# A change to a kernel

A Trainium2 kernel in Tile. Each change is traced through the code before it is run; then its result is given, and at the end why.

## The inputs

From the reference program:

~~~python
D_MODEL = 1024
BATCH = 1
SEQ = 1024
DEPTH = 1
DEC_BATCH = 8
DEC_SEQ = 4
PAST_LEN = 4096
PAGE_SIZE = 128
ATTN_WIDTH = D_MODEL // 2
HEAD_DIM = 64
N_HEADS = ATTN_WIDTH // HEAD_DIM
N_KV_HEADS = 2
GROUP = N_HEADS // N_KV_HEADS
KV_WIDTH = N_KV_HEADS * HEAD_DIM
WINDOW = 128
POOL_WIDTH = D_MODEL - ATTN_WIDTH
POOL_WINDOWS = (2, 4, 8, 16)
N_POOL_GROUPS = len(POOL_WINDOWS)
POOL_GROUP_WIDTH = POOL_WIDTH // N_POOL_GROUPS
POOL_STATE = max(POOL_WINDOWS) - 1
IN_WIDTH = ATTN_WIDTH + 2 * KV_WIDTH + POOL_WIDTH
MIX_WIDTH = ATTN_WIDTH + POOL_WIDTH
D_FF = ((8 * D_MODEL + 3 * 256 - 1) // (3 * 256)) * 256
PLE_DIM = 256
EPS = 1e-6
kernel_name = "hymba_pool_swa_sink_decoder_step"
_drawn_inputs = setup_inputs
def setup_inputs(seed: int = 0) -> dict:
    key = jax.random.key(seed)
    ks = jax.random.split(key, 24)
    f32 = jnp.float32
    def nrm(k, shape, scale):
        return jax.random.normal(k, shape, f32) * scale
    def gain(k, shape):
        return 1.0 + 0.1 * jax.random.normal(k, shape, f32)
    return {
        "x_prompt": nrm(ks[0], (BATCH, SEQ, D_MODEL), 1.0),
        "x_sample": nrm(ks[1], (DEC_BATCH, DEC_SEQ, D_MODEL), 1.0),
        "p_prompt": nrm(ks[2], (DEPTH, BATCH, SEQ, PLE_DIM), 1.0),
        "p_sample": nrm(ks[3], (DEPTH, DEC_BATCH, DEC_SEQ, PLE_DIM), 1.0),
        "cache_k": nrm(ks[4], (DEPTH, DEC_BATCH, WINDOW, N_KV_HEADS, HEAD_DIM), 1.0),
        "cache_v": nrm(ks[5], (DEPTH, DEC_BATCH, WINDOW, N_KV_HEADS, HEAD_DIM), 1.0),
        "state_pool": nrm(ks[6], (DEPTH, DEC_BATCH, POOL_STATE, POOL_WIDTH), 1.0),
        "norm_mix_pre": gain(ks[7], (DEPTH, D_MODEL)),
        "norm_mix_post": gain(ks[8], (DEPTH, D_MODEL)),
        "norm_ffn_pre": gain(ks[9], (DEPTH, D_MODEL)),
        "norm_ffn_post": gain(ks[10], (DEPTH, D_MODEL)),
        "w_in": nrm(ks[11], (DEPTH, D_MODEL, IN_WIDTH), D_MODEL ** -0.5),
        "w_out": nrm(ks[12], (DEPTH, MIX_WIDTH, D_MODEL), MIX_WIDTH ** -0.5),
        "attn_sinks": nrm(ks[13], (DEPTH, N_HEADS), 0.5),
        "w_pool": nrm(ks[14], (DEPTH, N_POOL_GROUPS, POOL_GROUP_WIDTH, POOL_GROUP_WIDTH), POOL_GROUP_WIDTH ** -0.5),
        "pool_scale": gain(ks[15], (DEPTH, POOL_WIDTH)),
        "w_gate": nrm(ks[16], (DEPTH, D_MODEL, D_FF), D_MODEL ** -0.5),
        "w_up": nrm(ks[17], (DEPTH, D_MODEL, D_FF), D_MODEL ** -0.5),
        "w_down": nrm(ks[18], (DEPTH, D_FF, D_MODEL), D_FF ** -0.5),
        "w_ple": nrm(ks[19], (DEPTH, PLE_DIM, D_MODEL), PLE_DIM ** -0.5),
        "w_ple_gate": nrm(ks[20], (DEPTH, D_MODEL, D_MODEL), D_MODEL ** -0.5),
    }
def setup_inputs(seed=0):
    import zlib
    import numpy as np
    out = dict(_drawn_inputs(seed))
    spreads = {}
    factors = {'attn_sinks': 8.0}
    for name, (base, spread) in spreads.items():
        noise = np.random.default_rng([zlib.crc32(name.encode()), seed]).standard_normal(out[name].shape)
        drawn = base * np.exp(spread * noise) if base else spread * noise
        out[name] = __import__('jax').numpy.asarray(drawn.astype(out[name].dtype))
    for name, factor in factors.items():
        out[name] = (out[name] * factor).astype(out[name].dtype)
    return out
~~~

## The kernel

This version passes the check below. Parts that the changes do not touch are left out, as marked.

~~~python
from contextlib import ExitStack
import numpy as np
import concourse.bass as bass
import concourse.tile as tile
from concourse import mybir
from concourse._compat import with_exitstack
from concourse.masks import make_identity
F32 = mybir.dt.float32
F32R = mybir.dt.float32r
AF = mybir.ActivationFunctionType
ALU = mybir.AluOpType
AX = mybir.AxisListType
P = 128
D = 1024
KC = D // P
SEQ = 1024
NDEC, DSEQ = 8, 4
T = SEQ + NDEC * DSEQ
G = 3
N = T // G
NS = (N,) * G
OFF = tuple(N * g for g in range(G + 1))
NX = N
TB = 3
WIN = 128
NB = SEQ // WIN
PW = (2, 4, 8, 16)
PST = 15
FFC = 22
SLAB = 2
NSLAB = FFC // SLAB
AHEAD = 5
LOOK = 4
PLE = 256
EPS = 1e-6
NEG = -1.0e30
UPRE = 16
UEXT = PST + DSEQ
ULEN = UPRE + SEQ + NDEC * UEXT
W_PAIRS = 4
W_RAW = 3
WARM = 8
A_SLOTS = 28
# ... lines 44 to 75 left out
):
    nc = tc.nc
    te, ve, se, ge = nc.tensor, nc.vector, nc.scalar, nc.gpsimd
    cpool = ctx.enter_context(tc.tile_pool(name="cpool", bufs=1))
    wpool = ctx.enter_context(tc.tile_pool(name="wpool", bufs=1))
    apool = ctx.enter_context(tc.tile_pool(name="apool", bufs=1))
    spool = ctx.enter_context(tc.tile_pool(name="spool", bufs=2))
    psum = ctx.enter_context(tc.tile_pool(name="psum", bufs=8, space=bass.MemoryType.PSUM))
    dpool = ctx.enter_context(tc.tile_pool(name="dpool", bufs=1, space=bass.MemoryType.DRAM))
    cnt = [0]
    def nm(s):
        cnt[0] += 1
        return f"{s}{cnt[0]}"
    def act_tile(shape, dt=F32, s="a"):
        return apool.tile(shape, dt, tag="a", bufs=A_SLOTS, name=nm(s))
    def half(g, dt=F32, s="h"):
        return act_tile([P, 4, NS[g]], dt, s)
    pinned = [False]
    def mt(out, src):
        ins = te.transpose(out, src, ident)
        if pinned[0]:
            tc.keep_in_program_order(ins)
    def mm(*args, **kw):
        ins = te.matmul(*args, **kw)
        if pinned[0]:
            tc.keep_in_program_order(ins)
    def bank():
        return psum.tile([P, 512], F32, tag="b", name=nm("b"))
    def tmp(n, s="t", dt=F32):
        return spool.tile([P, n], dt, tag="tmp", bufs=6, name=nm(s), padded_shape=[P, NX])
    def const(shape, src=None, s="c", dt=F32):
        t = cpool.tile(shape, dt, name=nm(s))
        if src is not None:
            nc.scalar.dma_start(t, src)
        return t
    gn = const([P, 4, KC], gains)
    psc, skp, skd = const([P, 4]), const([P, 8]), const([P, 2])
    ident = const([P, P])
    make_identity(nc, ident)
    ones = const([P, P])
    ge.memset(ones, 1.0)
    ones_r = const([P, P], dt=F32R)
    ge.tensor_copy(ones_r, ones)
# ... lines 119 to 121 left out
    fixed = [False]
    def fix(ins):
        if fixed[0]:
            tc.keep_in_program_order(ins)
    def split(hi, lo, src):
        fix(se.copy(hi, src))
        fix(ve.tensor_tensor(lo, src, hi.bitcast(F32), op=ALU.subtract))
    raws, pairs = {}, {}
    def w_load(j):
        if j >= len(plan) or j in raws:
            return
        src, shape = plan[j]
        t = wpool.tile(shape, F32, tag="wr", bufs=W_RAW, name=nm("wr"))
        nc.sync.dma_start(t, src)
        raws[j] = t
    def w_tile(shape, s):
        return wpool.tile(shape, F32R, tag="wp", bufs=2 * W_PAIRS, name=nm(s))
    def w_split(j, home=None):
        if j >= len(plan) or j in pairs:
            return
        w_load(j)
        shape = plan[j][1]
        hi, lo = (home(shape, F32R) if home else w_tile(shape, s) for s in ("wh", "wl"))
        split(hi, lo, raws[j])
        pairs[j] = (hi, lo)
    def weights(j, ahead=W_PAIRS - 1):
        for i in range(j, j + ahead + 1):
            w_split(i)
            w_load(i + 1)
        return pairs[j]
    def add_plan(src, shape):
        plan.append((src, shape))
        return len(plan) - 1
    U0 = [add_plan(w_in[6 + c], [P, KC, P]) for c in range(4)]
    WK = add_plan(w_in[0], [P, KC, P])
    WV = add_plan(w_in[1], [P, KC, P])
    WQ = [add_plan(w_in[2 + c], [P, KC, P]) for c in range(4)]
    WOP = [add_plan(w_out_a[1, j], [P, 4, 256]) for j in range(2)]
    WOA, WO = [], []
    for _ in range(2):
        WOA.append([add_plan(w_out_a[0, j], [P, 4, 256]) for j in range(2)])
        WO.append([None] * 4 + [add_plan(w_out_b[m], [P, KC, P]) for m in range(4)])
    WALK = [(s, (2,)) for s in range(AHEAD)]
    WALK += [(s, (0, 1, 2)) for s in range(AHEAD, NSLAB)]
    WALK += [(s, (0, 1)) for s in range(AHEAD)]
    ITEMS = []
    def item(kind, *js):
        ITEMS.append((kind, js))
        return len(ITEMS) - 1
    def direct_item(src, shape):
        return item("direct", add_plan(src, shape))
    WGU, WD = [], []
    for s, gs in WALK:
        pairs_of = []
        for i in range(SLAB):
            c = SLAB * s + i
            jg = direct_item(w_gu[c, 0], [P, KC, P])
            if 0 not in gs:
                ju = direct_item(w_gu[c, 1], [P, KC, P])
            if i == 0 and WD:
                last_s = WALK[len(WD) - 1][0]
                WD[-1] = [direct_item(w_dn[last_s, j], [P, SLAB, 512]) for j in range(2)]
            if 0 in gs:
                ju = direct_item(w_gu[c, 1], [P, KC, P])
            js = item("sums", ITEMS[jg][1][0], ITEMS[ju][1][0]) if 0 in gs else None
            pairs_of.append((jg, ju, js))
        WGU.append(pairs_of)
        WD.append(None)
    WPE = [[], []]
    def plan_ple(n, m):
        wp = direct_item(w_ple[m // 4], [P, 2, 512]) if m % 4 == 0 else WPE[n][-1][0]
        WPE[n].append((wp, direct_item(w_pg[m], [P, KC, P])))
    FIRST = 1
    for m in range(FIRST):
        plan_ple(0, m)
    WD[-1] = [direct_item(w_dn[WALK[-1][0], j], [P, SLAB, 512]) for j in range(2)]
    for m in range(FIRST, KC):
        plan_ple(0, m)
    PAIRS = ((1, 0), (3, 2), (5, 4), (7, 6))
    W1 = {a: WPE[0][a] if a == KC - 1 else None for a, _ in PAIRS}
    wp1 = WPE[0][-1][0]
    wp0 = None
    for a in (5, 3, 1):
        if a == 3:
            wp0 = item("home", add_plan(w_ple[0], [P, 2, 512]))
        W1[a] = (wp0 if a < 4 else wp1), direct_item(w_pg[a], [P, KC, P])
    W2 = {}
    for a, b in PAIRS:
        ja = ITEMS[W1[a][1]][1][0] if a == 1 else add_plan(w_pg[a], [P, KC, P])
        jb = add_plan(w_pg[b], [P, KC, P])
        if a == 5:
            wp0 = item("home", add_plan(w_ple[1], [P, 2, 512]))
        W2[a] = wp0, item("half", jb), item("sums", ja, jb)
    made = {}
    def need(k, ahead=LOOK):
        for i in range(len(made), min(k + ahead + 1, len(ITEMS))):
            kind, js = ITEMS[i]
            if kind in ("direct", "home"):
                w_split(js[0], act_tile if kind == "home" else None)
                made[i] = pairs[js[0]]
            elif kind == "half":
                w_load(js[0])
                t = w_tile([P, KC, P], "w2")
                made[i] = t[:, 0:4, :], t[:, 4:8, :]
                split(*made[i], raws[js[0]][:, 4:8, :])
            else:
                for j in js:
                    w_load(j)
                made[i] = w_sums(*(raws[j] for j in js))
            for kind, js in ITEMS[i + 1 : i + 3]:
                for j in js:
                    w_load(j)
        return made[k]
    def gemm(ps, ops, start=True, stop=True):
        last = len(ops) - 1
        for i, (wh, wl, xh, xl) in enumerate(ops):
            mm(ps, wh, xh, start=start and i == 0, stop=False)
            mm(ps, wh, xl, start=False, stop=False)
            mm(ps, wl, xh, start=False, stop=stop and i == last)
    def ops8(w, xs):
        wh, wl = w
        return [
            (wh[:, k, :], wl[:, k, :], xs[k // 4][0][:, k % 4, :], xs[k // 4][1][:, k % 4, :])
            for k in range(KC)
        ]
    ordered = [True]
    def order(ins):
        if ordered[0]:
            tc.keep_in_program_order(ins)
    def rstd_steps(acc, wait=14, even=False):
        n = acc.shape[1]
        at = (0, P, n - P)
        sm = bank()
        for i, lo in enumerate(at + at[2:] * even):
            mm(sm[:, i : i + 1], acc[:, lo : lo + P], ones[:, 0:1], start=True, stop=True)
        sd = spool.tile([P, TB], F32, tag="sd", name=nm("sd"))
        se.activation(sd, sm[:, :TB], AF.Sqrt, bias=epst, scale=1.0 / D)
        ve.reciprocal(sd, sd)
        hl = spool.tile([P, 2, TB], F32R, tag="hl", name=nm("hl"))
        ve.tensor_copy(hl[:, 0], sd)
        ve.tensor_tensor(hl[:, 1], sd, hl[:, 0].bitcast(F32), op=ALU.subtract)
        dg = spool.tile([P, 2, 3 * P], F32R, tag="dg", name=nm("dg"))[:, :, :n]
        f = hl.bitcast(F32)
        rest = n - 2 * P
        dg1 = lambda: ve.tensor_tensor(
            dg[:, :, : 2 * P].rearrange("p h (i k) -> p h i k", k=P),
            ident.unsqueeze(1).unsqueeze(1).to_broadcast([P, 2, 2, P]),
            f[:, :, 0:2].unsqueeze(3).to_broadcast([P, 2, 2, P]),
            op=ALU.mult,
        )
        dg2 = lambda: ve.tensor_tensor(
            dg[:, :, 2 * P :],
            ident[:, P - rest :].unsqueeze(1).to_broadcast([P, 2, rest]),
            f[:, :, 2:3].to_broadcast([P, 2, rest]),
            op=ALU.mult,
        )
        order(dg1())
        order(dg2())
        yield 6, wait
        ps = bank()
        for h in range(2):
            mm(ps[:, :n], ones_r, dg[:, h], start=h == 0, stop=h == 1)
        return ps[:, :n]
    def acc_tile(g):
        return spool.tile([P, NS[g]], F32, tag=f"acc{g}", bufs=1, name=nm("acc"))
    def sum_halves(sqs, g):
        a, b = sqs
        add = ve.tensor_tensor(a, a, b, op=ALU.add)
        if g == 1:
            order(add)
        ve.tensor_tensor(a[:, 0:2, :], a[:, 0:2, :], a[:, 2:4, :], op=ALU.add)
        acc = acc_tile(g)
        ve.tensor_tensor(acc, a[:, 0, :], a[:, 1, :], op=ALU.add)
        return acc
    def bc4(r):
        return r.unsqueeze(1).to_broadcast([P, 4, r.shape[1]])
    def load(dst, src):
        tc.keep_in_program_order(nc.sync.dma_start(dst, src))
    tc.keep_in_program_order(se.activation(const([P, 1]), epst, AF.Sqrt))
    warm = bank()
    for _ in range(WARM):
        te.matmul(warm[:, :P], ones, ones, start=True, stop=True)
    xr = {}
    def x_load(g, h, n=1):
        xr[g, h] = half(g, s="xr")
        for c in range(0, 4, 4 // n):
            cs = slice(c, c + 4 // n)
            k = slice(4 * h + c, 4 * h + c + 4 // n)
            load(xr[g, h][:, cs, :], x[:, k, OFF[g] : OFF[g + 1]])
    xs, acc1, r1 = [[None] * 2 for _ in range(G)], [None] * G, [None] * G
    def x_operand(g, h, behind=False):
        t = xr[g, h]
        hi, lo = half(g, F32R), half(g, F32R)
        for c in range(4):
            gc = gn[:, 0, 4 * h + c : 4 * h + c + 1]
            fix(se.activation(hi[:, c, :], t[:, c, :], AF.Identity, scale=gc))
            ins = ve.scalar_tensor_tensor(
                lo[:, c, :], t[:, c, :], gc, hi[:, c, :].bitcast(F32), op0=ALU.mult, op1=ALU.subtract
            )
            (order if behind else fix)(ins)
        xs[g][h] = hi, lo
    def x_squares(g):
        sqs = [xr[g, h] for h in range(2)]
        for t in sqs:
            fix(se.activation(t, t, AF.Square))
        acc1[g] = sum_halves(sqs, g)
    def u_load(c, h):
        j = U0[c]
        if h == 0:
            shape = plan[j][1]
            raws[j] = act_tile(shape) if c == 3 else wpool.tile(shape, F32, tag="wr", bufs=W_RAW, name=nm("wr"))
        load(raws[j][:, 4 * h : 4 * h + 4, :], plan[j][0][:, 4 * h : 4 * h + 4, :])
    def u_split(c, h):
        j = U0[c]
        if h == 0:
            pairs[j] = w_tile(plan[j][1], "wh"), w_tile(plan[j][1], "wl")
        split(*(t[:, 4 * h : 4 * h + 4, :] for t in pairs[j]), raws[j][:, 4 * h : 4 * h + 4, :])
# ... lines 339 to 365 left out
    for dst, src in ((psc, pscale), (skp, sink_p), (skd, sink_d)):
        load(dst, src)
    wpl = wpool.tile([P, 4, P], F32, tag="wr", bufs=W_RAW, name="wpl")
    nc.sync.dma_start(wpl, w_pool)
    mixp, mixa = [None] * G, [None] * G
    def mix_tiles(g):
        return half(g, F32R, "mh"), half(g, F32R, "ml")
# ... lines 373 to 381 left out
    def toks(a, g):
        lo, hi = UPRE + OFF[g], UPRE + min(SEQ, OFF[g + 1])
        parts = [(a[:, lo:hi], slice(0, hi - lo))]
        if hi - lo < NS[g]:
            d = a[:, UPRE + SEQ : ULEN].rearrange("p (b t) -> p b t", t=UEXT)
            parts.append((d[:, :, PST:], slice(hi - lo, NS[g])))
        return parts
    def like(a, v):
        return a.rearrange("p (b t) -> p b t", t=DSEQ) if len(v.shape) == 3 else a
# ... lines 391 to 395 left out
    def u_decode(c):
        return us[c][:, UPRE + SEQ : ULEN].rearrange("p (b t) -> p b t", t=UEXT)
    def u_prod(c, g, h):
        if h == 0:
            ups[c, g] = bank()
        ps = ups[c, g][:, : NS[g]]
        wh, wl = pairs[U0[c]]
        xh, xl = xs[g][h]
        for k in range(4):
            mm(ps, wh[:, 4 * h + k, :], xh[:, k, :], start=h == 0 and k == 0, stop=False)
            mm(ps, wh[:, 4 * h + k, :], xl[:, k, :], start=False, stop=False)
        for k in range(4):
            mm(ps, wl[:, 4 * h + k, :], xh[:, k, :], start=False, stop=h == 1 and k == 3)
    def u_evict(c, g):
        for v, cols in toks(us[c], g):
            ve.tensor_tensor(v, like(ups[c, g][:, cols], v), like(r1[g][:, cols], v), op=ALU.mult)
    def u_norm(steps, g):
        try:
            next(steps)
        except StopIteration as e:
            se.copy(acc1[g], e.value)
            r1[g] = acc1[g]
# ... lines 418 to 425 left out
    x_operand(2, 0, behind=True)
# ... lines 427 to 478 left out
    def u_mix(c):
        for g in range(G):
            ps = bank()
            hi, lo = mixp[g][0][:, c, :], mixp[g][1][:, c, :]
            gemm(ps[:, : NS[g]], [(wplh[:, c, :], wpll[:, c, :], hi, lo)])
            gc = psc[:, c : c + 1]
            se.activation(hi, ps[:, : NS[g]], AF.Identity, scale=gc)
            ve.scalar_tensor_tensor(lo, ps[:, : NS[g]], gc, hi.bitcast(F32), op0=ALU.mult, op1=ALU.subtract)
# ... lines 487 to 506 left out
    QS = P + DSEQ
# ... lines 508 to 520 left out
        ps = bank()
# ... lines 522 to 529 left out
    ps = bank()
# ... lines 531 to 534 left out
        at = lo_tok
# ... lines 536 to 546 left out
    def softmax(t, nh, scale, sk, nsk):
        mx = spool.tile([P, nh], F32, tag="mx", name=nm("mx"))
        ve.tensor_reduce(mx, t, axis=AX.X, op=ALU.max)
        nmx = spool.tile([P, nh], F32, tag="nmx", name=nm("nmx"))
        ve.scalar_tensor_tensor(nmx, mx, -scale, nsk, op0=ALU.mult, op1=ALU.min)
        es = spool.tile([P, nh], F32, tag="es", name=nm("es"))
        ve.tensor_tensor(es, sk, nmx, op=ALU.add)
        se.activation(es, es, AF.Exp)
        sm = spool.tile([P, nh], F32, tag="sm", name=nm("sm"))
# ... lines 556 to 559 left out
        ve.tensor_tensor(sm, sm, es, op=ALU.add)
        ve.reciprocal(sm, sm)
        nk = t.shape[2]
        ge.tensor_tensor(t, t, sm.unsqueeze(2).to_broadcast([P, nh, nk]), op=ALU.mult)
    def m4(i, n=4):
        return am[:, i, :].unsqueeze(1).to_broadcast([P, n, WIN])
    def v4(a):
        return a.rearrange("p (c k) -> p c k", k=WIN)
# ... lines 568 to 570 left out
        first = (b - w + 1) * WIN
# ... lines 572 to 622 left out
        for cols, hs in heads:
            for o, qs in zip(os2, halves):
                mm(o[cols, :256], vmix[:, b, cols], ptx[:, hs, qs], start=True, stop=False)
        for kv, (cols, hs) in enumerate(heads):
# ... lines 627 to 634 left out
    NK = WIN + NDEC * DSEQ
# ... lines 636 to 639 left out
    def dscores():
        t = act_tile([P, 2, NK])
        kvs = [(kv, slice(64 * kv, 64 * kv + 64), bank()) for kv in range(2)]
        for b in range(NDEC):
            for _, rows, ps in kvs:
                mm(ps[:, :WIN], qm[rows, b * P : (b + 1) * P], ckt[rows, b, :], start=b == 0, stop=b == NDEC - 1)
        for _, rows, ps in kvs:
            mm(ps[:, WIN:NK], qd[rows], kT[rows, SEQ:], start=True, stop=True)
        for kv, _, ps in kvs:
            ve.tensor_tensor(t[:, kv, :], ps[:, :NK], dmt[:, kv, :], op=ALU.add)
        softmax(t, 2, 0.125, skd, nskd)
        return t
    def dturned(t):
        pt = act_tile([P, 4, P])
        ps = bank()
        for kv in range(2):
            mt(ps[:, kv * P : (kv + 1) * P], t[:, kv, :WIN])
            mt(ps[: NDEC * DSEQ, (2 + kv) * P : (3 + kv) * P], t[:, kv, WIN:])
        two = ps.rearrange("p (k r) -> p k r", r=P)
        ve.tensor_copy(pt[:, 0:2, :], two[:, 0:2, :])
        ve.tensor_copy(pt[: NDEC * DSEQ, 2:4, :], two[: NDEC * DSEQ, 2:4, :])
        return pt
    def dvalues(pt, o):
        heads = [slice(64 * kv, 64 * kv + 64) for kv in range(2)]
        for kv, cols in enumerate(heads):
# ... lines 665 to 675 left out
    def out_pool(m, g):
        wh, wl = weights(WOP[m // 2], 1)
        cols = slice((m % 2) * P, (m % 2 + 1) * P)
        ps = bank()
        hi, lo = mixp[g]
        gemm(ps[:, : NS[g]], [(wh[:, k, cols], wl[:, k, cols], hi[:, k, :], lo[:, k, :]) for k in range(4)])
        se.copy(ys[g][0][:, m, :], ps[:, : NS[g]])
    acc = [acc_tile(g) for g in range(G)]
    def squares_into(acc_g, src, first):
        if first:
            se.activation(acc_g, src, AF.Square)
        else:
            sq = tmp(src.shape[-1], "sq")
            se.activation(sq, src, AF.Square)
            ve.tensor_tensor(acc_g, acc_g, sq, op=ALU.add)
    def out_attn(m, g):
        wh, wl = weights(WOA[g != 2][m // 2], 1)
        cols = slice((m % 2) * P, (m % 2 + 1) * P)
        ps = bank()
        hi, lo = mixa[g]
        gemm(ps[:, : NS[g]], [(wh[:, k, cols], wl[:, k, cols], hi[:, k, :], lo[:, k, :]) for k in range(4)])
        yv = ys[g][0][:, m, :]
        ve.tensor_tensor(yv, yv, ps[:, : NS[g]], op=ALU.add)
        squares_into(acc[g], yv, m == 0)
        se.activation(yv, yv, AF.Identity, scale=gn[:, 1, m : m + 1])
    def out_proj(m, g):
        w = weights(WO[g != 2][m], 0)
        ps = bank()
        if ys[g][1] is None:
            ys[g][1] = half(g, s="y")
        gemm(ps[:, : NS[g]], ops8(w, [mixa[g], mixp[g]]))
        se.activation(ys[g][1][:, m - 4, :], ps[:, : NS[g]], AF.Identity, scale=gn[:, 1, m : m + 1])
        squares_into(acc[g], ps[:, : NS[g]], False)
    fill = [(out_pool, m, g) for m in range(4) for g in (2, 0, 1)]
    fill += [(out_attn, m, 2) for m in range(4)] + [(out_proj, m, 2) for m in range(4, KC)]
    def filler(n):
        for _ in range(n):
            if fill:
                f, *at = fill.pop(0)
                f(*at)
# ... lines 716 to 749 left out
    x1d = [[dpool.tile([P, 4, NS[g]], F32, name=nm("x1d")) for _ in range(2)] for g in range(G)]
    fs = [None, None, []]
    now, dve = [0.0], [0.0]
    chains = []
    share = [0.6]
    def turn(n):
        now[0] += n
        for ch in [ch for ch in chains if ch[2]] or list(chains):
            while ch in chains and ch[1] <= now[0]:
                try:
                    load, wait = next(ch[0])
                except StopIteration:
                    chains.remove(ch)
                    break
                dve[0] = max(dve[0], now[0]) + load / share[0]
                ch[1] = dve[0] + wait
    def chain(steps, wait=0, alone=False):
        chains.append([steps, now[0] + wait, alone])
    def finish(ch_list):
        for ch in ch_list:
            for _ in ch[0]:
                pass
            chains.remove(ch)
    def ffn_steps(g):
        r = yield from rstd_steps(acc[g])
        for yh, xh in zip(ys[g], x1[g]):
            ve.tensor_tensor(yh, yh, bc4(r), op=ALU.mult)
            ve.tensor_tensor(xh, xh, yh, op=ALU.add)
            se.activation(yh, xh, AF.Square)
            yield 20, 0
        yield 0, 13
        acc2 = sum_halves(ys[g], g)
        yield 20, 6
        r = yield from rstd_steps(acc2, even=g == 1)
        for h in range(2):
            nc.sync.dma_start(x1d[g][h], x1[g][h])
            for c in range(4):
                k = 4 * h + c
                ve.scalar_tensor_tensor(
                    ys[g][h][:, c, :], x1[g][h][:, c, :], gn[:, 2, k : k + 1], r, op0=ALU.mult, op1=ALU.mult
                )
            yield 14, 0
            if (g, h) == (1, 0):
                t_sum("T1")
                yield 20, 0
            else:
                op = f_operand(ys[g][h], g)
                yield 10, 0
                if g == 2:
                    fs[2].append(op)
                else:
                    f7[f"B{h + 1}{g + 1}"] = op
        if g == 1:
            for name in ("T3", "T2", "T4"):
                t_sum(name)
                yield 20, 0
    def f_operand(src, g):
        hi, lo = half(g, F32R, "fh"), half(g, F32R, "fl")
        split(hi, lo, src)
        return hi, lo
    f7 = {}
    def t_sum(name):
        (b11, b21), (b12, b22) = ys[0], ys[1]
        out, a, b = {
            "T1": (b11, b12, b11),
            "T3": (b12, b22, b12),
            "T2": (b22, b22, b11),
            "T4": (b21, b21, b22),
        }[name]
        ve.tensor_tensor(out, a, b, op=ALU.subtract)
        f7[name] = f_operand(out, 0)
    pinned[0] = True
    chain(ffn_steps(2), 8, alone=True)
# ... lines 823 to 826 left out
    for m in range(4, KC):
        weights(WO[1][m], 0)
    for m in range(4, KC):
        out_proj(m, 0)
        turn(24)
    chain(ffn_steps(0), 19)
    for m in range(4, KC):
        out_proj(m, 1)
        need(0, m - 4)
        turn(24)
    chain(ffn_steps(1), 19)
    finish(chains[:-2])
    share[0] = 0.45
    hid = [None] * G
    new_hid = [None] * G
    def hid_put(g, slot, ht):
        split(new_hid[g][:, slot, :], new_hid[g][:, SLAB + slot, :], ht)
    def w_sums(a1, a2):
        a11, a12, a21, a22 = a1[:, 0:4, :], a1[:, 4:8, :], a2[:, 0:4, :], a2[:, 4:8, :]
        for out, a, b, op in (
            (a22, a21, a22, ALU.add),
            (a21, a11, a21, ALU.subtract),
            (a11, a22, a11, ALU.subtract),
            (a12, a12, a11, ALU.subtract),
        ):
            ge.tensor_tensor(out, a, b, op=op)
        two = []
        for src in (a1, a2):
            hl = w_tile([P, KC, P], "sh"), w_tile([P, KC, P], "sl")
            split(*hl, src)
            two.append(hl)
        (s24, s31) = two
        return {"S2": quarter(s24, 0), "S4": quarter(s24, 1), "S3": quarter(s31, 0), "S1": quarter(s31, 1)}
    def ops4(w, x):
        return [(w[0][:, k, :], w[1][:, k, :], x[0][:, k, :], x[1][:, k, :]) for k in range(4)]
    def quarter(w, h):
        return tuple(t[:, 4 * h : 4 * h + 4, :] for t in w)
    def gate_up(items, slot, gs, pending):
        ig, iu, is_ = items
        n = N
        def product(w, x):
            ps = bank()
            gemm(ps[:, :n], ops4(w, x))
            turn(12)
            return ps[:, :n]
        def direct(w):
            ps = bank()
            gemm(ps[:, :n], ops8(w, fs[2]))
            turn(24)
            return ps[:, :n]
        def add(out, a, ps):
            ve.tensor_tensor(out, a, ps, op=ALU.add)
        wg = need(ig)
        if 0 in gs:
            p1 = tmp(n, "p1")
            se.copy(p1, product(quarter(wg, 0), f7["B11"]))
        if 2 in gs:
            sl = tmp(n, "sl")
            se.activation(sl, direct(wg), AF.Silu)
        if 0 in gs:
            c11 = tmp(n, "c11")
            add(c11, p1, product(quarter(wg, 1), f7["B21"]))
            se.activation(c11, c11, AF.Silu)
        if pending and 0 in gs:
            pending()
        wu = need(iu)
        if 2 in gs:
            ve.tensor_tensor(sl, sl, direct(wu), op=ALU.mult)
        for g in gs:
            if slot == 0:
                new_hid[g] = half(g, F32R, "hid")
        if 2 in gs:
            hid_put(2, slot, sl)
        if pending and 0 not in gs:
            pending()
        if 0 not in gs:
            return
        if 2 not in gs:
            p4 = product(quarter(wu, 1), f7["T4"])
        s = need(is_)
        add(p1, p1, product(s["S2"], f7["T2"]))
        u3 = tmp(n, "u3")
        add(u3, p1, product(s["S3"], f7["T3"]))
        c21 = tmp(n, "c21")
        if 2 in gs:
            p4 = product(quarter(wu, 1), f7["T4"])
        add(c21, u3, p4)
        ve.tensor_tensor(c21, c21, c11, op=ALU.mult)
        hid_put(0, slot, c21)
        p5 = product(s["S1"], f7["T1"])
        add(u3, u3, p5)
        add(p1, p1, p5)
        add(p1, p1, product(s["S4"], f7["B22"]))
        se.activation(p1, p1, AF.Silu)
        ve.tensor_tensor(u3, u3, p1, op=ALU.mult)
        hid_put(1, slot, u3)
    os_ = [None] * G
    def down(n, m, g):
        wh, wl = need(WD[n][m // 4], 0 if n == len(WALK) - 1 else LOOK)
        cols = slice((m % 4) * P, (m % 4 + 1) * P)
        ps = bank()
        v = ps[:, : NS[g]]
        gemm(v, [(wh[:, k, cols], wl[:, k, cols], hid[g][:, k, :], hid[g][:, SLAB + k, :]) for k in range(SLAB)])
        turn(6)
        if os_[g] is None:
            os_[g] = [half(g, s="o") for h in range(2)]
        o = os_[g][m // 4][:, m % 4, :]
        if (g, m) not in begun:
            begun.add((g, m))
            se.copy(o, v)
        else:
            ve.tensor_tensor(o, o, v, op=ALU.add)
    begun = set()
    x2 = [[None] * 2 for _ in range(G)]
    x2s = [None] * G
    pls = [None] * G
    acc3 = [None] * G
    def last_down(n, m, g):
        down(n, m, g)
        if m == 0:
            acc3[g] = acc_tile(g)
        squares_into(acc3[g], os_[g][m // 4][:, m % 4, :], m == 0)
    e7 = {}
    def e_sum(name):
        (b11, b21), (b12, b22) = x2[0], x2[1]
        (t1, t3), (t2, t4) = os_[0], os_[1]
        out, a, b = {
            "T1": (t1, b12, b11),
            "T3": (t3, b22, b12),
            "T2": (t2, b22, t1),
            "T4": (t4, b21, t2),
        }[name]
        ve.tensor_tensor(out, a, b, op=ALU.subtract)
        e7[name] = f_operand(out, 0)
    def ple_steps(g):
        pl = half(g, F32R, "pl")
        pls[g] = pl[:, 0:2, :], pl[:, 2:4, :]
        for k in range(2):
            pr = tmp(NS[g], "pr")
            nc.sync.dma_start(pr, p[:, k, OFF[g] : OFF[g + 1]])
            split(pl[:, k, :], pl[:, 2 + k, :], pr)
        x2s[g] = []
        for h in range(2):
            x2[g][h] = half(g, s="x2")
            nc.sync.dma_start(x2[g][h], x1d[g][h])
        r = yield from rstd_steps(acc3[g], 28)
        behind = tc.keep_in_program_order if g == 2 else lambda ins: ins
        for h in range(2):
            yh, xh = os_[g][h], x2[g][h]
            behind(ve.tensor_tensor(yh, yh, bc4(r), op=ALU.mult))
            for c in range(4):
                k = 4 * h + c
                behind(
                    ve.scalar_tensor_tensor(
                        xh[:, c, :], yh[:, c, :], gn[:, 3, k : k + 1], xh[:, c, :], op0=ALU.mult, op1=ALU.add
                    )
                )
                if g == 2 and c % 2:
                    yield 6, 0
            yield 12 if g == 2 else 24, 0
            if g == 2:
                x2s[g].append(f_operand(xh, g))
            elif (g, h) != (1, 0):
                e7[f"B{h + 1}{g + 1}"] = f_operand(xh, g)
            yield 10, 0
        if g == 1:
            for name in ("T1", "T2", "T3", "T4"):
                e_sum(name)
                yield 20, 0
    END = len(WALK) - 1
    def downs(n):
        s, gs = WALK[n]
        hid[:] = old_hid
        for half_m in (range(4), range(4, KC)):
            for g in (2, 0, 1):
                for m in half_m:
                    if g in gs:
                        (last_down if g == 2 and s == NSLAB - 1 else down)(n, m, g)
        if s == NSLAB - 1:
            share[0] = 0.1
            chain(ple_steps(2), 19)
    for n, (s, gs) in enumerate(WALK):
        if n == AHEAD:
            finish(list(chains))
        old_hid = list(new_hid)
        for i in range(SLAB):
            gate_up(WGU[n][i], i, gs, (lambda: downs(n - 1)) if i == 0 and n else None)
    finish(list(chains))
    share[0] = 0.7
    early = {}
    def embed(wp, m, g):
        ph, pl = pls[g]
        wh, wl = need(wp)
        cols = slice((m % 4) * P, (m % 4 + 1) * P)
        pp = bank()
        gemm(pp[:, :N], [(wh[:, k, cols], wl[:, k, cols], ph[:, k, :], pl[:, k, :]) for k in range(2)])
        turn(6)
        return pp[:, :N]
    def embed_early(wp, m, g, tiles=[None, None]):
        if m % 4 == 0:
            tiles[m // 4] = half(g, s="pp")
        v = tiles[m // 4][:, m % 4, :]
        se.copy(v, embed(wp, m, g))
        early[m, g] = v
    def ple_end(gate, wp, m, g):
        pp = early.pop((m, g)) if (m, g) in early else embed(wp, m, g)
        sg = tmp(N, "sg")
        se.activation(sg, gate, AF.Sigmoid)
        xm = x2[g][m // 4][:, m % 4, :]
        ve.tensor_tensor(sg, sg, pp, op=ALU.mult)
        yo = tmp(N, "yo")
        ve.tensor_tensor(yo, sg, xm, op=ALU.add)
        nc.sync.dma_start(y_o[:, m, OFF[g] : OFF[g + 1]], yo)
    def ple_out(m, g):
        wp, w = WPE[0][m]
        need(wp)
        pg = bank()
        gemm(pg[:, :N], ops8(need(w), x2s[g]))
        turn(24)
        ple_end(pg[:, :N], wp, m, g)
    def product(w, x):
        ps = bank()
        gemm(ps[:, :N], ops4(w, x))
        turn(12)
        return ps[:, :N]
    p1s = []
    def ple_first(a):
        wp, w = W1[a]
        need(wp)
        wg = need(w)
        if not p1s:
            p1s.append(half(0, s="p1"))
        p1 = p1s[0][:, a // 2, :]
        se.copy(p1, product(quarter(wg, 0), e7["B11"]))
        c11 = tmp(N, "c11")
        ve.tensor_tensor(c11, p1, product(quarter(wg, 1), e7["B21"]), op=ALU.add)
        ple_end(c11, wp, a, 0)
    def ple_rest(a, b):
        wp, w, js = W2[a]
        p1 = p1s[0][:, a // 2, :]
        def add(out, x, ps):
            ve.tensor_tensor(out, x, ps, op=ALU.add)
# ... lines 1069 to 1076 left out
        u3 = tmp(N, "u3")
        add(u3, p1, product(s["S3"], e7["T3"]))
        if early_s4:
            add(p1, p1, s4)
        c21 = tmp(N, "c21")
        add(c21, u3, p4)
        ple_end(c21, wp, b, 0)
        p5 = product(s["S1"], e7["T1"])
        add(u3, u3, p5)
        add(p1, p1, p5)
        ple_end(u3, wp, b, 1)
        if not early_s4:
            add(p1, p1, product(s["S4"], e7["B22"]))
        ple_end(p1, wp, a, 1)
    hid[:] = new_hid
    for m in range(FIRST):
        ple_out(m, 2)
    for m in range(KC):
        last_down(END, m, 0)
    chain(ple_steps(0), 24)
    for m in range(KC):
        last_down(END, m, 1)
    chain(ple_steps(1), 54)
    for m in range(FIRST):
        embed_early(WPE[0][m][0], m, 0)
    for m in range(FIRST, KC):
        ple_out(m, 2)
        embed_early(WPE[0][m][0], m, 0)
    finish(chains[:1])
    for a in (7, 5, 3, 1):
        ple_first(a)
    for m in range(4):
        embed_early(W1[1][0], m, 1)
    finish(list(chains))
    for a, b in PAIRS:
        ple_rest(a, b)
_OUTS = [
    ("y", (P, KC, T)),
    ("kp", (P, WIN)),
    ("vp", (P, P)),
# ... lines 1117 to 1130 left out
    tiles = lambda w: w.reshape(w.shape[0] // P, P, w.shape[1] // P, P).transpose(2, 1, 0, 3)
# ... lines 1132 to 1164 left out
def kernel(**inputs):
# ... lines 1166 to 1169 left out
    for name, a in _layout(inputs).items():
        arrays[f"in_{name}_dram"] = a
        args.append(nc.dram_tensor(f"in_{name}_dram", a.shape, mybir.dt.from_np(a.dtype), kind="ExternalInput").ap())
    for name, shape in _OUTS:
        args.append(nc.dram_tensor(f"out_{name}_dram", shape, F32, kind="ExternalOutput").ap())
# ... lines 1175 to 1191 left out
~~~

## The check

Each version is built for the chip and then run in the instruction-level simulator with its race detector on. The run must end, and the outputs must be finite and agree with the reference within bounds. A version can fail by a data race, a semaphore race, a deadlock, NaN or inf, wrong values, a read of memory that it has not written, or a refusal by the build. The simulator fills memory that was never written with NaN and refuses most reads of bytes that still belong to an earlier tile. Tile gives a tile its slot at its first write; tiles of one tag take their slots in the order in which the code first writes them, while other ready work may be reordered; a deadlock over slots is found when the kernel is built. The race detector takes semaphore waits and drains, with what follows from them, as order. Queue order serves between TensorE's matmuls and transposes, except in the row-tile case below; on another engine it does not order a compute instruction's write after an earlier compute instruction's read, whatever the distance. It also counts as data races, when nothing orders them, two engines on one PSUM bank and 32-partition quadrant, reads included; two matmuls from different row tiles of one tiling mode into one bank and quadrant; and two Pool instructions in which different Q7 cores both read or both write the same 16 partitions, the cores being counted from each operand's start partition. A wait on an engine's compute instruction covers its earlier compute instructions. Most reads of SBUF or PSUM bytes last written under another tensor's name are refused, padding included.

## Change 1, to the kernel above

~~~diff
--- before.py
+++ after.py
@@ -102,7 +102,9 @@
     def bank():
         return psum.tile([P, 512], F32, tag="b", name=nm("b"))
     def tmp(n, s="t", dt=F32):
-        return spool.tile([P, n], dt, tag="tmp", bufs=6, name=nm(s), padded_shape=[P, NX])
+        return spool.tile([P, n], dt, tag="tmp", bufs=5, name=nm(s), padded_shape=[P, NX])
+    def kept(s):
+        return spool.tile([P, N], F32, tag="hk", bufs=4, name=nm(s))
     def const(shape, src=None, s="c", dt=F32):
         t = cpool.tile(shape, dt, name=nm(s))
         if src is not None:
@@ -161,9 +163,10 @@
     for _ in range(2):
         WOA.append([add_plan(w_out_a[0, j], [P, 4, 256]) for j in range(2)])
         WO.append([None] * 4 + [add_plan(w_out_b[m], [P, KC, P]) for m in range(4)])
-    WALK = [(s, (2,)) for s in range(AHEAD)]
-    WALK += [(s, (0, 1, 2)) for s in range(AHEAD, NSLAB)]
-    WALK += [(s, (0, 1)) for s in range(AHEAD)]
+    FIRST2 = tuple(range(NSLAB - 2 * AHEAD + 1, NSLAB, 2))
+    WALK = [(s, (2,)) for s in FIRST2]
+    WALK += [(s, (0, 1) if s in FIRST2 else (0, 1, 2)) for s in range(NSLAB)]
+    LAST2 = max(n for n, (_, gs) in enumerate(WALK) if 2 in gs)
     ITEMS = []
     def item(kind, *js):
         ITEMS.append((kind, js))
@@ -178,7 +181,7 @@
             jg = direct_item(w_gu[c, 0], [P, KC, P])
             if 0 not in gs:
                 ju = direct_item(w_gu[c, 1], [P, KC, P])
-            if i == 0 and WD:
+            if i == 0 and WD and 2 in WALK[len(WD) - 1][1]:
                 last_s = WALK[len(WD) - 1][0]
                 WD[-1] = [direct_item(w_dn[last_s, j], [P, SLAB, 512]) for j in range(2)]
             if 0 in gs:
@@ -187,15 +190,22 @@
             pairs_of.append((jg, ju, js))
         WGU.append(pairs_of)
         WD.append(None)
+    SETS = [list(range(i, min(i + 2, NSLAB))) for i in range(0, NSLAB, 2)]
+    QUARTER = {"P1": "11", "P2": "12", "P4": "22"}
+    FIVE, TWO = ("P1", "P4", "P2", "S3", "S2"), ("S1", "S4")
+    OPERAND = {"P1": "B11", "P2": "B21", "P4": "T4", "S2": "T2", "S3": "T3", "S1": "T1", "S4": "B22"}
+    STEPS = [(k, (0, 1)) for k in FIVE + TWO]
+    STEPS += [(k, at) for at in ((2, 3), (4, 5)) for k in FIVE]
+    STEPS += [(k, (2, 3, 4, 5)) for k in TWO]
+    WDN = {}
+    for k, at in STEPS:
+        for e in at:
+            WDN[k, e] = item("quarter" if k in QUARTER else "dsum", k, e, at if e == at[-1] else ())
     WPE = [[], []]
     def plan_ple(n, m):
         wp = direct_item(w_ple[m // 4], [P, 2, 512]) if m % 4 == 0 else WPE[n][-1][0]
         WPE[n].append((wp, direct_item(w_pg[m], [P, KC, P])))
-    FIRST = 1
-    for m in range(FIRST):
-        plan_ple(0, m)
-    WD[-1] = [direct_item(w_dn[WALK[-1][0], j], [P, SLAB, 512]) for j in range(2)]
-    for m in range(FIRST, KC):
+    for m in range(KC):
         plan_ple(0, m)
     PAIRS = ((1, 0), (3, 2), (5, 4), (7, 6))
     W1 = {a: WPE[0][a] if a == KC - 1 else None for a, _ in PAIRS}
@@ -213,6 +223,35 @@
             wp0 = item("home", add_plan(w_ple[1], [P, 2, 512]))
         W2[a] = wp0, item("half", jb), item("sums", ja, jb)
     made = {}
+    quarters = {}
+    def q_load(q, e):
+        if (q, e) not in quarters:
+            n = len(SETS[e])
+            shape = [P, n, 512]
+            if q == "11" and e > 1:
+                t = wpool.tile(shape, F32, tag="wr", bufs=W_RAW, name=nm("wq"))
+            else:
+                t = act_tile(shape, s="wq")
+            s0 = SETS[e][0]
+            row, col = int(q[1]) - 1, int(q[0]) - 1
+            nc.sync.dma_start(t, w_dn[s0 : s0 + n, col, :, row, :].rearrange("s p n -> p s n"))
+            quarters[q, e] = t
+        return quarters[q, e]
+    def q_loads(kind, js):
+        for q in {"P1": ("11",), "P4": ("22", "21"), "P2": ("12",)}.get(js[0], ()):
+            q_load(q, js[1])
+    def q_split(t):
+        hl = w_tile(t.shape, "qh"), w_tile(t.shape, "ql")
+        split(*hl, t)
+        return hl
+    def q_sum(k, e):
+        out, a, b, op = {
+            "S1": ("22", "21", "22", ALU.add),
+            "S3": ("21", "11", "21", ALU.subtract),
+            "S2": ("11", "22", "11", ALU.subtract),
+            "S4": ("12", "12", "11", ALU.subtract),
+        }[k]
+        ge.tensor_tensor(q_load(out, e), q_load(a, e), q_load(b, e), op=op)
     def need(k, ahead=LOOK):
         for i in range(len(made), min(k + ahead + 1, len(ITEMS))):
             kind, js = ITEMS[i]
@@ -224,13 +263,25 @@
                 t = w_tile([P, KC, P], "w2")
                 made[i] = t[:, 0:4, :], t[:, 4:8, :]
                 split(*made[i], raws[js[0]][:, 4:8, :])
+            elif kind == "quarter":
+                made[i] = q_split(q_load(QUARTER[js[0]], js[1]))
+                for n in {"P4": ("S1", "S3", "S2"), "P2": ("S4",)}.get(js[0], ()):
+                    for e in js[2]:
+                        q_sum(n, e)
+            elif kind == "dsum":
+                out = {"S1": "22", "S3": "21", "S2": "11", "S4": "12"}[js[0]]
+                made[i] = q_split(q_load(out, js[1]))
             else:
                 for j in js:
                     w_load(j)
                 made[i] = w_sums(*(raws[j] for j in js))
             for kind, js in ITEMS[i + 1 : i + 3]:
-                for j in js:
-                    w_load(j)
+                if kind not in ("quarter", "dsum"):
+                    for j in js:
+                        w_load(j)
+            for kind, js in ITEMS[i + 1 : i + 7]:
+                if kind in ("quarter", "dsum"):
+                    q_loads(kind, js)
         return made[k]
     def gemm(ps, ops, start=True, stop=True):
         last = len(ops) - 1
@@ -837,10 +888,41 @@
     chain(ffn_steps(1), 19)
     finish(chains[:-2])
     share[0] = 0.45
-    hid = [None] * G
-    new_hid = [None] * G
-    def hid_put(g, slot, ht):
-        split(new_hid[g][:, slot, :], new_hid[g][:, SLAB + slot, :], ht)
+    hid, new_hid = [None], [None]
+    staged = {}
+    spilled = {}
+    def hid_put(slot, ht):
+        split(new_hid[0][:, slot, :], new_hid[0][:, SLAB + slot, :], ht)
+    def stage(key, pair, src):
+        e = next(i for i, ps in enumerate(SETS) if pair in ps)
+        i = SETS[e].index(pair)
+        if (key, e) not in staged:
+            staged[key, e] = act_tile([P, 2, 2, N], F32R, "st")
+        t = staged[key, e]
+        split(t[:, 0, i, :], t[:, 1, i, :], src)
+        if i == len(SETS[e]) - 1:
+            d = dpool.tile([P, 2, 2, N], F32, name=nm("xd"))
+            nc.sync.dma_start(d[:, :, : i + 1], t[:, :, : i + 1].bitcast(F32))
+            spilled[key, e] = d
+    evens = []
+    def pair_put(pair, slot, h0, h1):
+        def sub(out, a, b):
+            ve.tensor_tensor(out, a, b, op=ALU.subtract)
+        if slot == 0:
+            stage("B11", pair, h0)
+            sub(h0, h1, h0)
+            stage("T1", pair, h0)
+            evens[:] = h0, h1
+            return
+        t1, b12 = evens
+        stage("B21", pair, h0)
+        stage("B22", pair, h1)
+        sub(t1, h1, t1)
+        stage("T2", pair, t1)
+        sub(h0, h0, t1)
+        stage("T4", pair, h0)
+        sub(b12, h1, b12)
+        stage("T3", pair, b12)
     def w_sums(a1, a2):
         a11, a12, a21, a22 = a1[:, 0:4, :], a1[:, 4:8, :], a2[:, 0:4, :], a2[:, 4:8, :]
         for out, a, b, op in (
@@ -861,7 +943,7 @@
         return [(w[0][:, k, :], w[1][:, k, :], x[0][:, k, :], x[1][:, k, :]) for k in range(4)]
     def quarter(w, h):
         return tuple(t[:, 4 * h : 4 * h + 4, :] for t in w)
-    def gate_up(items, slot, gs, pending):
+    def gate_up(items, pair, slot, gs, pending):
         ig, iu, is_ = items
         n = N
         def product(w, x):
@@ -892,11 +974,10 @@
         wu = need(iu)
         if 2 in gs:
             ve.tensor_tensor(sl, sl, direct(wu), op=ALU.mult)
-        for g in gs:
+        if 2 in gs:
             if slot == 0:
-                new_hid[g] = half(g, F32R, "hid")
-        if 2 in gs:
-            hid_put(2, slot, sl)
+                new_hid[0] = half(2, F32R, "hid")
+            hid_put(slot, sl)
         if pending and 0 not in gs:
             pending()
         if 0 not in gs:
@@ -905,34 +986,34 @@
             p4 = product(quarter(wu, 1), f7["T4"])
         s = need(is_)
         add(p1, p1, product(s["S2"], f7["T2"]))
-        u3 = tmp(n, "u3")
+        u3 = kept("u3")
         add(u3, p1, product(s["S3"], f7["T3"]))
-        c21 = tmp(n, "c21")
+        c21 = kept("c21")
         if 2 in gs:
             p4 = product(quarter(wu, 1), f7["T4"])
         add(c21, u3, p4)
         ve.tensor_tensor(c21, c21, c11, op=ALU.mult)
-        hid_put(0, slot, c21)
         p5 = product(s["S1"], f7["T1"])
         add(u3, u3, p5)
         add(p1, p1, p5)
         add(p1, p1, product(s["S4"], f7["B22"]))
         se.activation(p1, p1, AF.Silu)
         ve.tensor_tensor(u3, u3, p1, op=ALU.mult)
-        hid_put(1, slot, u3)
+        pair_put(pair, slot, c21, u3)
     os_ = [None] * G
-    def down(n, m, g):
-        wh, wl = need(WD[n][m // 4], 0 if n == len(WALK) - 1 else LOOK)
+    def down(n, m):
+        wh, wl = need(WD[n][m // 4])
         cols = slice((m % 4) * P, (m % 4 + 1) * P)
         ps = bank()
-        v = ps[:, : NS[g]]
-        gemm(v, [(wh[:, k, cols], wl[:, k, cols], hid[g][:, k, :], hid[g][:, SLAB + k, :]) for k in range(SLAB)])
+        v = ps[:, : NS[2]]
+        h = hid[0]
+        gemm(v, [(wh[:, k, cols], wl[:, k, cols], h[:, k, :], h[:, SLAB + k, :]) for k in range(SLAB)])
         turn(6)
-        if os_[g] is None:
-            os_[g] = [half(g, s="o") for h in range(2)]
-        o = os_[g][m // 4][:, m % 4, :]
-        if (g, m) not in begun:
-            begun.add((g, m))
+        if os_[2] is None:
+            os_[2] = [half(2, s="o") for h in range(2)]
+        o = os_[2][m // 4][:, m % 4, :]
+        if m not in begun:
+            begun.add(m)
             se.copy(o, v)
         else:
             ve.tensor_tensor(o, o, v, op=ALU.add)
@@ -941,11 +1022,79 @@
     x2s = [None] * G
     pls = [None] * G
     acc3 = [None] * G
-    def last_down(n, m, g):
-        down(n, m, g)
-        if m == 0:
+    def finished(m, g):
+        first = acc3[g] is None
+        if first:
             acc3[g] = acc_tile(g)
-        squares_into(acc3[g], os_[g][m // 4][:, m % 4, :], m == 0)
+        o = os_[g][m // 4][:, m % 4, :]
+        squares_into(acc3[g], o, first)
+        se.activation(o, o, AF.Identity, scale=gn[:, 3, m : m + 1])
+    sums7 = {}
+    xops = {}
+    def x_get(n):
+        if n < len(STEPS):
+            k, at = STEPS[n]
+            for e in at:
+                key = OPERAND[k]
+                if (key, e) not in xops:
+                    w = len(SETS[e])
+                    t = act_tile([P, 2, 2, N], F32R, "xo")
+                    nc.sync.dma_start(t[:, :, :w].bitcast(F32), spilled[key, e][:, :, :w])
+                    xops[key, e] = t
+    def down7(n):
+        k, at = STEPS[n]
+        final = n >= len(STEPS) - len(FIVE + TWO)
+        for i in range(n, n + 2):
+            x_get(i)
+        if k not in sums7:
+            sums7[k] = half(0, s="u")
+            if len(sums7) == len(FIVE + TWO):
+                os_[0] = [sums7["P2"], sums7["P4"]]
+                os_[1] = [sums7["P1"], sums7["S3"]]
+        banks = [bank() for _ in range(4)] if len(at) > 2 else [None] * 4
+        def part(j, e):
+            wh, wl = need(WDN[k, e], 2)
+            x = xops[OPERAND[k], e]
+            cols = slice(j * P, (j + 1) * P)
+            ops = [(wh[:, i, cols], wl[:, i, cols], x[:, 0, i, :], x[:, 1, i, :]) for i in range(len(SETS[e]))]
+            gemm(banks[j][:, :N], ops, e == at[0], e == at[-1])
+            turn(3 * len(ops))
+        if len(at) > 2:
+            for e in at[:-1]:
+                for j in range(4):
+                    part(j, e)
+        for j in range(4):
+            if len(at) > 2:
+                part(j, at[-1])
+            else:
+                banks[j] = bank()
+                for e in at:
+                    part(j, e)
+            v = banks[j][:, :N]
+            u = {q: t[:, j, :] for q, t in sums7.items()}
+            def add(out, a, b):
+                ve.tensor_tensor(out, a, b, op=ALU.add)
+            if n < len(FIVE + TWO):
+                se.copy(u[k], v)
+                continue
+            add(u[k], u[k], v)
+            if not final:
+                continue
+            if k == "P2":
+                add(u["P2"], u["P1"], u["P2"])
+                finished(j, 0)
+            elif k == "S2":
+                add(u["P1"], u["P1"], u["S2"])
+                add(u["S3"], u["S3"], u["P1"])
+                add(u["P4"], u["P4"], u["S3"])
+                finished(4 + j, 0)
+            elif k == "S1":
+                add(u["S3"], u["S3"], u["S1"])
+                add(u["P1"], u["P1"], u["S1"])
+                finished(4 + j, 1)
+            elif k == "S4":
+                add(u["P1"], u["P1"], u["S4"])
+                finished(j, 1)
     e7 = {}
     def e_sum(name):
         (b11, b21), (b12, b22) = x2[0], x2[1]
@@ -970,20 +1119,11 @@
             x2[g][h] = half(g, s="x2")
             nc.sync.dma_start(x2[g][h], x1d[g][h])
         r = yield from rstd_steps(acc3[g], 28)
-        behind = tc.keep_in_program_order if g == 2 else lambda ins: ins
         for h in range(2):
             yh, xh = os_[g][h], x2[g][h]
-            behind(ve.tensor_tensor(yh, yh, bc4(r), op=ALU.mult))
-            for c in range(4):
-                k = 4 * h + c
-                behind(
-                    ve.scalar_tensor_tensor(
-                        xh[:, c, :], yh[:, c, :], gn[:, 3, k : k + 1], xh[:, c, :], op0=ALU.mult, op1=ALU.add
-                    )
-                )
-                if g == 2 and c % 2:
-                    yield 6, 0
-            yield 12 if g == 2 else 24, 0
+            ve.tensor_tensor(yh, yh, bc4(r), op=ALU.mult)
+            ve.tensor_tensor(xh, xh, yh, op=ALU.add)
+            yield 20, 0
             if g == 2:
                 x2s[g].append(f_operand(xh, g))
             elif (g, h) != (1, 0):
@@ -993,26 +1133,26 @@
             for name in ("T1", "T2", "T3", "T4"):
                 e_sum(name)
                 yield 20, 0
-    END = len(WALK) - 1
     def downs(n):
-        s, gs = WALK[n]
         hid[:] = old_hid
-        for half_m in (range(4), range(4, KC)):
-            for g in (2, 0, 1):
-                for m in half_m:
-                    if g in gs:
-                        (last_down if g == 2 and s == NSLAB - 1 else down)(n, m, g)
-        if s == NSLAB - 1:
-            share[0] = 0.1
-            chain(ple_steps(2), 19)
+        for m in range(KC):
+            down(n, m)
+            if n == LAST2:
+                finished(m, 2)
     for n, (s, gs) in enumerate(WALK):
         if n == AHEAD:
             finish(list(chains))
         old_hid = list(new_hid)
         for i in range(SLAB):
-            gate_up(WGU[n][i], i, gs, (lambda: downs(n - 1)) if i == 0 and n else None)
+            first = i == 0 and n and 2 in WALK[n - 1][1]
+            gate_up(WGU[n][i], s, i, gs, (lambda: downs(n - 1)) if first else None)
+        if n == len(WALK) - 1:
+            x_get(0)
+    share[0] = 0.3
+    chain(ple_steps(2), 24)
+    for n in range(len(STEPS) - 2):
+        down7(n)
     finish(list(chains))
-    share[0] = 0.7
     early = {}
     def embed(wp, m, g):
         ph, pl = pls[g]
@@ -1088,21 +1228,15 @@
         if not early_s4:
             add(p1, p1, product(s["S4"], e7["B22"]))
         ple_end(p1, wp, a, 1)
-    hid[:] = new_hid
-    for m in range(FIRST):
-        ple_out(m, 2)
+    chain(ple_steps(0), 24)
+    down7(len(STEPS) - 2)
+    down7(len(STEPS) - 1)
+    share[0] = 0.7
+    chain(ple_steps(1), 24)
     for m in range(KC):
-        last_down(END, m, 0)
-    chain(ple_steps(0), 24)
-    for m in range(KC):
-        last_down(END, m, 1)
-    chain(ple_steps(1), 54)
-    for m in range(FIRST):
-        embed_early(WPE[0][m][0], m, 0)
-    for m in range(FIRST, KC):
         ple_out(m, 2)
         embed_early(WPE[0][m][0], m, 0)
-    finish(chains[:1])
+    finish(chains[:-1])
     for a in (7, 5, 3, 1):
         ple_first(a)
     for m in range(4):
~~~

### Trace

1. Hunks in order.
- `tmp` goes from 6 to 5 bufs, and `kept` adds tag "hk" with 4 bufs of [P, 352] F32.
- `WALK` is rebuilt from `FIRST2`, with `LAST2`.
- `WD` items exist only for entries with group 2.
- `SETS`, `STEPS` and `WDN` add "quarter" and "dsum" items; `FIRST` goes.
- `q_load`, `q_split` and `q_sum` use tags "a", "wr" and "wp", with Pool adds in place. `need` gains two kinds and a six-item load window.
- `stage` and `pair_put` write "a" tiles and spill them to DRAM.
- `gate_up` passes u3 and c21 to `pair_put`; `down` serves group 2 only.
- `finished`, `x_get` and `down7` replace the group 0 and 1 down products.
- `ple_steps` takes pre-scaled `os_`; the tail is re-sequenced.

2. Walk. `range(NSLAB - 2 * AHEAD + 1, NSLAB, 2)` is range(2, 11, 2), so `FIRST2` is 2, 4, 6, 8, 10. `WALK` has 5 + 11 = 16 entries. Group 2 meets those five slabs, then 0, 1, 3, 5, 7, 9, which is all eleven once. `LAST2` is 14 (slab 9).
Could `downs` meet a `WD` of None? It is called only where `2 in WALK[n - 1][1]`, the condition that plans the item. Entry 14's down runs inside entry 15, and `old_hid` is then entry 14's hid. Item order there (jg, WD, ju, sums) matches the needs.

3. Algebra of the operands. Slot 0 gives B11 = h0, then `sub(h0, h1, h0)` makes T1 = B12 - B11. Slot 1 makes T2 = B22 - T1, T4 = B21 - T2 and T3 = B22 - B12. `evens` holds (T1, B12) in that order. Each `stage` reads its tile before the next in-place write, and Tile tracks both.

4. Algebra of the weights. `w_dn[s0 : s0 + n, col, :, row, :]` takes col from the first digit (output half) and row from the second (chunk in the slab), agreeing with the old [P, SLAB, 512] item.
Is a quarter overwritten before its plain split? 11 is split at P1 and 22 at P4. Only at P4's last e come S1 (into 22), S3 (into 21, with the old 11) and S2 = S1 - 11. S4 = 12 - S2 follows the split of 12 at P2. S2 into 11 comes after S3 read it. The order holds for both e.

5. Recombination. There are 7 + 10 + 2 = 19 steps, and `final` starts at n = 12. P2 final gives P1 + P2 = C11. S2 final gives U2 = P1 + S2, U3 = S3 + U2 and P4 + U3 = C21, with the sign right because T4 is negated. S1 gives C22 in S3 and U4 in P1, and S4 gives C12 in P1. These are `os_[0] = [P2, P4]` and `os_[1] = [P1, S3]`. `finished` squares first and scales by `gn[:, 3, ...]` second; the later row-wise r commutes with that. P1 is scaled only at S4, after its last reader.

6. Unwritten bytes. Set 5 holds one pair: `stage` fills index 0 and spills `: i + 1`. `x_get` reads `:w` with w = 1, and `part` loops over `len(SETS[e])`. No index-1 byte is read. DRAM tiles get unique names.

7. Slots of tag "a" (28), walk. fs 4, f7 14, os_[2] 2, hid 1 and staged 7 make exactly 28. In a mixed entry `pending` runs before the new hid's first write, so hid stays at 1. Staged tiles of the next set follow spills written earlier in the code.
Do early quarter loads overfill? At entry 14 slot 1, 11 of e0 and e1 are loaded; B11 and T1 of set 4 were completed and spilled at slot 0, leaving 26 + 2 = 28. In entry 15 fs is finished: f7 14, os 2 and eight quarters make 24, plus short-lived staged tiles.

8. Slots, `down7`. In steps (4, 5): u 7, group 2's PLE tiles 7 (x2 2, pl 1, x2s 4), x operands 4, S1/S4 quarters of e2 and e3 4, and 22, 21, 12 of e4 and e5 6. That is 28. At the last S2 step: x 2 + 4, q 8, u 7, PLE 7, again 28. At S1's entry S2's u and two split quarters are gone: x 8, q 6, u 6, PLE 7 = 27. Group 0's pl and x2 come after four parts, when T1 of e2 and 22 of e4 are released; any wait there is ended by matmuls whose operands already hold slots.
In the tail the T operands can exceed 28 in code order, but the remaining `ple_out` products need only wp and PSUM slots, so group 2's seven tiles still become free.

9. Tag "wr". 11 of e2 and e3 occupy two of three slots, and 11 of e4 and e5 load before S2's splits in code. The load of e5 waits for S2 of e2, whose split needs wp slots freed by matmuls. Those matmuls read x tiles in "a", and no "a" first write waits on "wr". No cycle closes. Two current pairs plus two ahead use eight "wp" slots.

10. "hk" and "tmp". Slot 0's u3 and c21 live through slot 1, two more join, which is four; the next pair's come after the last `stage`. "tmp" now carries p1, sl, c11 and sq, within five; `ple_rest` shows u3, c21, sg and yo, four (its left-out lines are not judged).

11. PSUM. A long step opens four banks, each its own tile, with `start` only at e = 2 and `stop` at e = 5. The first-matmul flag clears a whole bank's bits in its quadrants, as the Trainium skill's PSUM page states, so separate banks keep the four groups apart. Chain matmuls take other banks, four remaining.

12. Chains. `ple_steps(0)` starts after S2 final, when all eight `finished(..., 0)` are done; group 1 starts after S4. Could group 0 lag so that `finish(chains[:-1])` leaves it? It begins at turn 24 of 168 and its DVE shares come earlier, so it is ahead of or finished by group 1's sums.

13. New operand kinds. The spill and reload use `.bitcast(F32)` on both sides, so no cast arises on the sync queue; the Trainium skill's DMA page allows a cast only on SWDGE. The reloaded bytes are already F32R-rounded, and the matmul reads them from an F32R tile. Whether the builder insists on an engine as the producer of F32R, the Trainium skill does not say. Pool sums are SBUF only, and each DVE add has at most one PSUM input.

14. Space. "a" 28 × 5632 = 157696, wp 32768, wr 12288, tmp 7040, hk 5632, acc 4224, dg 6144: 225792 bytes. Padded to 32 bytes each, printed constants add 1792 and small spool tiles 384, near 227970 of 229376 active. The passing form already exceeded 208 KiB (221568 without constants), so that reserve does not bind here. Left-out constants prevent a full total; growth is 4224 bytes.

15. Weighing. No fault is certain. The remaining risks are tight space, the F32R tile written by DMA, and "a" at exactly 28. The riskiest access is the matmul on a reloaded x operand, closed by `nc.sync.dma_start(t[:, :, :w].bitcast(F32), spilled[key, e][:, :, :w])`, which fills every byte that is read. The forecast is a pass.

Verdict before the run: it passes the check (chance of passing: 73 in 100).

### Result

The version passed the check. It also gave the right result on a Trainium2 chip.

## Why change 1 passed

A near version deadlocked:

~~~text
DeadlockException: Deadlock detected!
Tile wr1281_8121 (needed by I-8122, InstDMACopy from kernel.py::137) is waiting for a slot of tag 'wr' of pool 'wpool' (bufs=3); all of that tag's slots are held by wq1259_7972, wq1264_8008, wr1263_8006.
If the tiles on a line above must be live at the same time, raise bufs= for their tag or give some of them another tag.
  line 1309, in kernel: with tile.TileContext(nc) as tc:
~~~

From that version to this one:

~~~diff
--- before.py
+++ after.py
@@ -229,5 +229,5 @@
             n = len(SETS[e])
             shape = [P, n, 512]
-            if q == "11":
+            if q == "11" and e > 1:
                 t = wpool.tile(shape, F32, tag="wr", bufs=W_RAW, name=nm("wq"))
             else:
~~~

The tightest place is tag "wr", three slots, around the last gate/up slab. `need` loads quarters up to six items early, so 11 of sets 0 and 1 is loaded while the last slab's `w_sums` still has to come. That "sums" item needs two raw weights in "wr" together, gate and up, and a 11 quarter is held until the S2 split, far later.

In the near version `if q == "11":` sent those two quarters to "wr" as well. The message shows the outcome: two `wq` tiles and `wr1263` hold all three slots, and `wr1281`, a weight load, waits. By the order of the loads, `wr1263` is likely the last gate weight and `wr1281` its up weight. The gate weight is released only by the sums that need the up weight, so nothing moves.

`if q == "11" and e > 1:` puts the first two in tag "a", where they just fit. Later ones enter "wr" after the last gate/up sums: sets 2, 3 and 4 take its three slots, set 5 waits for S2 of set 2, and no raw weight is asked for between. The rule, that a tag's slots go in code order, is stated in the check; the message shows only which tiles hold the slots.

The trace in hindsight. The reason is only partly reached. Step 9 rightly closes the later 11 quarters in "wr", and step 7 counts sets 0 and 1 in "a", 28 full, which recounts. Neither asks what those two would do beside the raw pair of the last sums, the case the near run shows.

Step 9's "no "a" first write waits on "wr"" is too wide: a "home" item writes `act_tile` operands split from a "wr" raw. Such items come only after the down steps. Step 8's "need only wp and PSUM slots" is too narrow: a `ple_out` weight is split from a raw in "wr", and `ple_end` takes "tmp" tiles.

The sums of steps 8, 12 and 14 recount: 28, 28, 27; 168; 225792. The result settles the space and F32R reload doubts, and step 8's tail above 28. Step 10 rested partly on left-out `ple_rest`.

To carry over. When prefetched tiles are moved into a small shared tag, list at each early load what else needs that tag before they are released, especially an item that needs two of its tiles at once.
